# A change to a kernel

A Trainium2 kernel in Tile. Each change is traced through the code before it is run; then its result is given, and at the end why.

## The inputs

From the reference program:

~~~python
D_MODEL = 2048
BATCH = 1
SEQ = 256
DEPTH = 2
GRID_W = 64
N_MIXERS = 2
HEAD_DIM = 128
A_HEADS = 16
A_KV_HEADS = 4
ROPE_THETA = 10000.0
A_Q_BLOCK = 128
A_QKV_WIDTH = (A_HEADS + 2 * A_KV_HEADS) * HEAD_DIM
B_GROUPS = ((128, 1), (512, 4), (2048, 16))
B_HEADS_PER_GROUP = 8
B_Q_BLOCK = 64
B_WIDTH = len(B_GROUPS) * B_HEADS_PER_GROUP * HEAD_DIM
B_QKV_WIDTH = 3 * B_WIDTH
REL_BUCKETS = 32
REL_MAX_DISTANCE = 1024
D_FF = 5632
CONV_WIDTH = 3
EPS = 1e-6
NEG_INF = -1e30
N_A_LAYERS = (DEPTH + 1) // 2
N_B_LAYERS = DEPTH // 2
kernel_name = "hybrid_axial_gqa_dilated_convffn_encoder"
_drawn_inputs = setup_inputs
def setup_inputs(seed: int = 0) -> dict:
    key = jax.random.key(seed)
    ks = jax.random.split(key, 16)
    f32 = jnp.float32
    nrm = lambda k, shape, sc: jax.random.normal(k, shape, f32) * sc
    return {
        "x": jax.random.normal(ks[0], (BATCH, SEQ, D_MODEL), f32),
        "a_w_qkv": nrm(ks[1], (N_A_LAYERS, D_MODEL, A_QKV_WIDTH), D_MODEL ** -0.5),
        "a_w_o": nrm(ks[2], (N_A_LAYERS, A_HEADS * HEAD_DIM, D_MODEL), (A_HEADS * HEAD_DIM) ** -0.5),
        "a_q_gain": 1.0 + nrm(ks[3], (N_A_LAYERS, HEAD_DIM), 0.02),
        "a_k_gain": 1.0 + nrm(ks[4], (N_A_LAYERS, HEAD_DIM), 0.02),
        "b_w_qkv": nrm(ks[5], (N_B_LAYERS, D_MODEL, B_QKV_WIDTH), D_MODEL ** -0.5),
        "b_w_o": nrm(ks[6], (N_B_LAYERS, B_WIDTH, D_MODEL), B_WIDTH ** -0.5),
        "rel_bias": nrm(ks[7], (REL_BUCKETS, len(B_GROUPS) * B_HEADS_PER_GROUP), 0.5),
        "mix_norm": 1.0 + nrm(ks[8], (DEPTH, D_MODEL), 0.02),
        "ffn_norm": 1.0 + nrm(ks[9], (DEPTH, D_MODEL), 0.02),
        "w_up": nrm(ks[10], (DEPTH, D_MODEL, 2 * D_FF), D_MODEL ** -0.5),
        "conv_w": nrm(ks[11], (DEPTH, CONV_WIDTH, 2 * D_FF), CONV_WIDTH ** -0.5),
        "conv_b": nrm(ks[12], (DEPTH, 2 * D_FF), 0.01),
        "w_down": nrm(ks[13], (DEPTH, D_FF, D_MODEL), D_FF ** -0.5),
        "final_norm": 1.0 + nrm(ks[14], (D_MODEL,), 0.02),
    }
def setup_inputs(seed=0):
    import zlib
    import numpy as np
    out = dict(_drawn_inputs(seed))
    spreads = {}
    factors = {'a_q_gain': 8.0,
     'a_k_gain': 8.0,
     'mix_norm': 8.0,
     'conv_b': 5.507,
     'final_norm': 21.625,
     'ffn_norm': 4.929,
     'rel_bias': 3.565}
    for name, (base, spread) in spreads.items():
        noise = np.random.default_rng([zlib.crc32(name.encode()), seed]).standard_normal(out[name].shape)
        drawn = base * np.exp(spread * noise) if base else spread * noise
        out[name] = __import__('jax').numpy.asarray(drawn.astype(out[name].dtype))
    for name, factor in factors.items():
        out[name] = (out[name] * factor).astype(out[name].dtype)
    return out
~~~

## The kernel

This version passes the check below. Parts that the changes do not touch are left out, as marked.

~~~python
from contextlib import ExitStack
import concourse.bass as bass
import concourse.tile as tile
from concourse import mybir
from concourse._compat import with_exitstack
F32 = mybir.dt.float32
F32R = mybir.dt.float32r
AF = mybir.ActivationFunctionType
ALU = mybir.AluOpType
AX = mybir.AxisListType
P = 128
D = 2048
NT = 256
NKT = D // P
# ... lines 15 to 19 left out
NRAW, NHL = 4, 4
AHEAD = 60
# ... lines 22 to 25 left out
def tile_encoder(ctx: ExitStack, tc: tile.TileContext, x, xT, w_a, w_ao, q_gain, k_gain, w_b, w_bo,
                 rel_bias, gains, w_up, conv, w_down, final_norm, rope, ident_c, onehot, out):
    nc = tc.nc
    PS = bass.MemoryType.PSUM
    cpool = ctx.enter_context(tc.tile_pool(name="cpool", bufs=1))
    hpool = ctx.enter_context(tc.tile_pool(name="hpool", bufs=1))
    spool = ctx.enter_context(tc.tile_pool(name="spool", bufs=1))
    small = ctx.enter_context(tc.tile_pool(name="small", bufs=2))
    accp = ctx.enter_context(tc.tile_pool(name="accp", bufs=4, space=PS))
    psp = ctx.enter_context(tc.tile_pool(name="psp", bufs=4, space=PS))
    dpool = ctx.enter_context(tc.tile_pool(name="dpool", bufs=1, space=bass.MemoryType.DRAM))
    ident = cpool.tile([P, P], F32, name="ident")
    gain = cpool.tile([P, 4, NKT], F32, name="gain")
# ... lines 39 to 46 stand in the diff
    h = hpool.tile([P, 2, D], F32, name="h")
    uid = [0]
    def nm(s):
        uid[0] += 1
        return f"{s}_{uid[0]}"
    def ps_tile():
        return psp.tile([P, 512], F32, tag="ps", name=nm("ps"))
    turn = [0]
    def copy(o, i):
        turn[0] ^= 1
        if turn[0]:
            nc.scalar.activation(o, i, AF.Copy)
        else:
            nc.vector.tensor_copy(o, i)
    pending, spare, beside = [], [], []
    def start(gen):
        if next(gen, StopIteration) is not StopIteration:
            pending.append(gen)
    def step(mid=False):
        if mid:
            beside[:] = [g for g in beside if next(g, StopIteration) is not StopIteration]
            return
        while pending:
            if next(pending[0], StopIteration) is not StopIteration:
                return
            pending.pop(0)
        if spare and next(spare[0], StopIteration) is StopIteration:
            spare.pop(0)
    def drain(keep=0):
        while len(pending) > keep or beside:
# ... lines 77 to 83 stand in the diff
                raws.append(spool.tile([P, 2, 512], F32, tag="raw", name=nm("raw"), bufs=NRAW))
            w = min(w, 1024)
            r = raws[-1].rearrange("p a c -> p (a c)")
            k = i % 2 if pieces == 4 else 0
            nc.sync.dma_start(r[:, k * w:(k + 1) * w], wap[:, i * w:(i + 1) * w])
            if mid is not None:
                mid(i)
        def mms(order):
# ... lines 92 to 98 stand in the diff
                nc.tensor.matmul(accs[m], xl[:, c], wh[:, j, :], start=False, stop=sp)
        hls = []
        for s in range(2):
            wh = spool.tile([P, 2, 512], F32R, tag="wh", name=nm("wh"), bufs=NHL)
            wl = spool.tile([P, 2, 512], F32R, tag="wl", name=nm("wl"), bufs=NHL)
            r = raws[s]
            with tc.high_priority(offset=AHEAD):
                for i in range(max(pieces // 2, 1)):
                    c = slice(i, i + 1) if pieces == 4 else slice(0, 2)
                    nc.scalar.activation(wh[:, c], r[:, c], AF.Copy)
                    nc.vector.tensor_tensor(wl[:, c], r[:, c], wh[:, c].bitcast(F32), ALU.subtract)
            hls.append((wh, wl))
            if not by_m:
                for kt in (2 * s, 2 * s + 1):
                    mms([(m, kt) for m in range(2)])
                    step(kt % 2 == 0)
        if by_m:
            mms([(m, kt) for m in range(2) for kt in range(4)])
    def new_acc():
        return [accp.tile([P, 512], F32, tag="acc", name=nm("acc")) for _ in range(2)]
    def project(w, n, lhs, kgs, by_m=False):
        accs = new_acc()
        for i, kg in enumerate(kgs):
            end = i == len(kgs) - 1
            feed(accs, lhs, kg, w[n, kg], i == 0, end, by_m and end)
        return accs
    def project_last(w, n, lhs, kgs, first_done, last_done):
        accs = new_acc()
        for i, kg in enumerate(kgs[:-2]):
            feed(accs, lhs, kg, w[n, kg], i == 0, False)
        tail = []
        for kg in kgs[-2:]:
            hls = []
            for i in range(2):
                raw, wh, wl = (spool.tile([P, 2, 512], dt, tag=t, name=nm(t), bufs=b)
                               for t, dt, b in (("raw", F32, NRAW), ("wh", F32R, NHL), ("wl", F32R, NHL)))
                nc.sync.dma_start(raw.rearrange("p a c -> p (a c)"), w[n, kg][:, i * 1024:(i + 1) * 1024])
                with tc.high_priority(offset=AHEAD):
                    nc.scalar.activation(wh, raw, AF.Copy)
                    nc.vector.tensor_tensor(wl, raw, wh.bitcast(F32), ALU.subtract)
                hls.append((wh, wl))
            tail.append((kg, hls))
        def mms(o, m, cols, kg, hls, first, last):
            for kt in range(4):
                (wh, wl), j = hls[kt // 2], kt % 2
                xh, xl = lhs[4 * kg + kt][:2]
                c = slice(m * P, (m + 1) * P)
                nc.tensor.matmul(o, xh[:, c], wh[:, j, cols], start=first and kt == 0, stop=False)
                nc.tensor.matmul(o, xh[:, c], wl[:, j, cols], start=False, stop=False)
                nc.tensor.matmul(o, xl[:, c], wh[:, j, cols], start=False, stop=last and kt == 3)
        for i, (kg, hls) in enumerate(tail):
            mms(accs[0], 0, slice(0, 512), kg, hls, False, i == 1)
        first_done(accs[0])
        mms(accs[1], 1, slice(0, 512), *tail[0], False, True)
        parts = []
        for a in range(2):
            o = ps_tile()[:, :NT]
            mms(o, 1, slice(a * NT, (a + 1) * NT), *tail[1], True, True)
            parts.append(o)
        last_done(accs[1], parts)
    def project2(w, n0, n1, lhs, kgs, late, first_done, hook=None, cuts=()):
        a0, a1 = new_acc(), new_acc()
        cuts = (0, *cuts, len(kgs) - late, len(kgs))
        for c0, c1 in zip(cuts, cuts[1:]):
            part, end = range(c0, c1), c1 == len(kgs)
            if end:
                drain()
            for accs, n in ((a0, n0), (a1, n1)):
                for i in part:
                    kg = kgs[i]
                    mid = hook and hook(n == n0, kg)
                    feed(accs, lhs, kg, w[n, kg], i == 0, i == len(kgs) - 1,
                         pieces=4 if hook and i < 2 else 2 if hook else 1, mid=mid)
                if end and n == n0:
                    first_done(a0)
        return a1
    def split_in_order(hi, lo, src):
        tc.keep_in_program_order(nc.scalar.activation(hi, src, AF.Copy))
        tc.keep_in_program_order(nc.vector.tensor_tensor(lo, src, hi.bitcast(F32), ALU.subtract))
# ... lines 178 to 184 left out
        nc.scalar.activation(hi, src, AF.Copy, scale=sc)
# ... lines 186 to 188 left out
    def mm3(o, lhsT, rhs, ls, rs, start, stop):
        (lh, ll), (rh, rl) = lhsT, rhs
# ... lines 191 to 193 left out
        nc.tensor.matmul(o, lh[ls], rh[rs], start=start, stop=False)
        nc.tensor.matmul(o, lh[ls], rl[rs], start=False, stop=False)
        nc.tensor.matmul(o, ll[ls], rh[rs], start=False, stop=stop)
    def pair_tile(pool, shape, tag, bufs=1, whole=False):
        if whole:
            return pool.tile(shape, F32, tag=tag + "h", name=nm(tag), bufs=bufs), None
        return tuple(pool.tile(shape, F32R, tag=tag + c, name=nm(tag + c), bufs=bufs) for c in "hl")
    def new_hT(kt):
        t = hpool.tile([P, 2 * NT], F32R, tag=f"x{kt}", name=nm("xh"))
        return t[:, :NT], t[:, NT:], t
    def pair_slot(kt, shape, dt=F32, name="pr"):
        return hpool.tile(shape, dt, tag=f"a{kt // 2}", name=nm(name))
    def new_slots(kts):
        slots = {}
        for kt in kts[::2]:
            t = pair_slot(kt, [P, 4, NT], F32R, "a")
            for j in range(2):
                slots[kt + j] = t[:, 2 * j], t[:, 2 * j + 1]
        return slots
# ... lines 213 to 216 left out
    def quad_tile(pool, tag, bufs=1):
        return pool.tile([P, 4, 8, 32], F32, tag=tag, name=nm("quad"), bufs=bufs)
    def wide_tile(pool, tag, bufs=1):
        return pool.tile([P, 8, P], F32, tag=tag, name=nm("wide"), bufs=bufs)
    def quad_T(quad, at, src):
        nc.vector.transpose(quad[:, :, at, :], src.rearrange("p (x c t) -> p c x t", c=4, t=32))
    def quad_move(o, quad, qcs=QC):
        for q, c in qcs:
            nc.gpsimd.tensor_copy(o[32 * c:32 * c + 32, :, 32 * q:32 * q + 32],
                                  quad[32 * q:32 * q + 32, c])
    def block_T(o, s, b, g):
        rows, cols = slice(32 * g, 32 * g + 32), slice(32 * b, 32 * b + 32)
        nc.vector.transpose(o[cols].rearrange("p a (m t) -> p a m t", m=2)[:, :, :, rows],
                            s[rows].rearrange("p m (a c) -> p a m c", c=P)[:, :, :, cols])
    next_space = [None]
    def late_transpose(hT, n, g, pool, tag):
        def put(kt, src):
            hT[kt] = new_hT(kt)
# ... lines 235 to 241 stand in the diff
                    block_T(t, h[:, :, n * 512:(n + 1) * 512], b, gr)
            yield
            for j in range(4):
                put(4 * n + j, t[:, j, :])
            return
        space, quad_tag, wide_tag = next_space[0]
        src = h[:, :, n * 512:(n + 1) * 512]
        quad, o = quad_tile(space, *quad_tag), wide_tile(space, *wide_tag)
        for m in range(2):
            quad_T(quad, slice(m, 8, 2), src[:, m])
        quad_move(o, quad, BY_POOL)
        yield
        for q, c in BY_ACT:
            nc.scalar.activation(o[32 * c:32 * c + 32, :, 32 * q:32 * q + 32], quad[32 * q:32 * q + 32, c], AF.Copy)
        for q, c in BY_DVE:
            rows, cols = slice(32 * q, 32 * q + 32), slice(32 * c, 32 * c + 32)
            nc.vector.transpose(o[cols, :, rows].rearrange("p (j m) t -> p j m t", m=2),
                                src[rows].rearrange("p m (j c) -> p j m c", c=P)[:, :, :, cols])
        yield
        yield
        for j in range(4):
            if j % 2 == 0:
                yield
            put(4 * n + j, o[:, 2 * j:2 * j + 2].rearrange("p m c -> p (m c)"))
    def rsqrt_mean(dst, ss, n, eps=EPS):
        w = ss.shape[-1]
        ms = small.tile([P, w], F32, tag="ms", name=nm("ms"))
        nc.vector.tensor_scalar(ms, ss, 1.0 / n, eps, op0=ALU.mult, op1=ALU.add)
        nc.gpsimd.tensor_tensor(dst, ms, nhalf[:, :w], ALU.pow)
    warm = spool.tile([P, 2, 512], F32R, tag="wl", name="warm", bufs=NHL)
    nc.vector.memset(warm[:, 0, :].bitcast(F32), 0.0)
    wps = ps_tile()
    for _ in range(NWARM):
        nc.tensor.matmul(wps, warm[:, 0, :P], warm[:, 0, :], start=True, stop=True)
    def finish_rstd(ss):
        tot = small.tile([P, 2], F32, tag="tot", name=nm("tot"))
        nc.vector.tensor_reduce(tot, ss, axis=AX.X, op=ALU.add)
        rstd = small.tile([P, 2], F32, tag="rstd", name=nm("rstd"))
        rsqrt_mean(rstd, tot, D)
        return rstd
    def add_residual(accs, n):
        for m in range(2):
            hs = h[:, m, n * 512:(n + 1) * 512]
            nc.vector.tensor_tensor(hs, accs[m], hs, ALU.add)
# ... lines 286 to 289 left out
    def load_taps(l):
        cr = spool.tile([P, 3, P], F32, tag="cr", name=nm("cr"), bufs=1)
        cw = spool.tile([P, NROW], F32, tag="cw", name=nm("cw"), bufs=1)
# ... lines 293 to 295 left out
        def turn():
            yield
            t = ps_tile()
            for a in range(3):
                w = min(P, NROW - a * P)
                nc.tensor.transpose(t[:, a * P:a * P + w], cr[:w, a, :], ident[:w, :w])
            nc.vector.tensor_copy(cw, t[:, :NROW])
        return cw, turn()
    def evac_scaled(pool, accs, rstd, bufs=2):
        o = pool.tile([P, 2, 512], F32, tag="stg", name=nm("stg"), bufs=bufs)
        for m in range(2):
            nc.scalar.activation(o[:, m, :], accs[m], AF.Copy, scale=rstd[:, m:m + 1])
        return o
# ... lines 309 to 323 stand in the diff
            us = [fp.tile([P, 4, 2, 129], F32, name=nm("u")) for _ in range(3)]
            for u in us:
                nc.gpsimd.memset(u[:, :, 0, P:], 0.0)
            def halves(v):
                return v.rearrange("p (m t) -> p m t", m=2)
            def conv(blk):
                n, u, c = blk
# ... lines 331 to 336 left out
                for j in range(4):
                    cj = halves(c[:, j])
                    for i, o in ((0, 0), (2, 1)):
                        nc.vector.scalar_tensor_tensor(cj, halves(flat[:, j, o:o + NT])[:, ::-1], tap(n, j, i), cj,
                                                       ALU.mult, ALU.add)
                    if j == 1:
                        yield
            def turned(s, u):
                quad = quad_tile(fp, "quad", 2)
                for m in range(2):
                    quad_T(quad, slice(m, 8, 2), s[:, m])
                for q, c in QC:
                    nc.gpsimd.tensor_copy(u[32 * c:32 * c + 32, :, :, 32 * q:32 * q + 32],
                                          quad[32 * q:32 * q + 32, c].rearrange("p (j m) t -> p j m t", m=2))
            def gate_gen(accs, blk, value):
                s = evac_scaled(fp, accs, rstd, 1)
                yield
                if value is None:
# ... lines 355 to 357 left out
                with tc.issue_after(value[4].pop()):
                    turned(s, blk[1])
            def product(value):
                n, u, cv, cg, made, _, _ = value
                yield from conv((n, u, cv))
                made.append(nc.gpsimd.tensor_tensor(cv, cg, cv, ALU.mult).ins)
            def value_gen(accs, blk, gate, last):
                s = evac_scaled(fp, accs, rstd, 1)
                yield
                turned(s, blk[1])
                for _ in range(1 if last else 4):
                    yield
                yield from conv(gate)
                nc.scalar.activation(gate[2], gate[2], AF.Silu)
                if last is not None:
                    yield
                    yield from act_split(last)
# ... lines 375 to 386 stand in the diff
                yield
                yield
                yield from act_split(value)
            def next_u():
# ... lines 391 to 396 stand in the diff
                for p in range(p0, p1):
                    k0 = 4 * (p - p0)
                    slots.update(new_slots(range(k0, k0 + 4)))
                    cg = fp.tile([P, 4, NT], F32, tag="cg", name=nm("cg"))
                    cv = fp.tile([P, 4, NT], F32, tag="cv", name=nm("cv"))
                    gate, value = (p, next_u(), cg), (NPAIR + p, next_u(), cv, cg, [], slots, k0)
                    def gate_done(accs, gate=gate, last_value=last_value):
                        start(gate_gen(accs, gate, last_value))
                    if p == 0:
                        va = project2(w_up[l], 0, NPAIR, hT, kgs, 1, gate_done)
                    else:
                        gate_done(project(w_up[l], p, hT, kgs))
                        va = project(w_up[l], NPAIR + p, hT, kgs)
# ... lines 410 to 416 stand in the diff
                        for m in range(2):
                            cols = slice(n * 512, (n + 1) * 512)
# ... lines 419 to 425 stand in the diff
                        return
# ... lines 427 to 433 stand in the diff
                def root(sc, base):
                    ms = small.tile([P, 1], F32, tag="ms", name=nm("ms"))
                    nc.vector.tensor_scalar(ms, sc, 1.0 / D, base, op0=ALU.mult, op1=ALU.add)
                    r = small.tile([P, 1], F32, tag="rstd", name=nm("rstd"))
                    nc.gpsimd.tensor_tensor(r, ms, nhalf[:, :1], ALU.pow)
                    return r
                outv = out.rearrange("(p m) c -> m p c", m=2)
# ... lines 441 to 447 stand in the diff
                        nc.vector.tensor_scalar(hs, hs, r, None, op0=ALU.mult)
                def send(m, c0, c1, eng):
                    eng.dma_start(outv[m, :, c0:c1], h[:, m, c0:c1])
                def first_out(acc):
                    hs = h[:, 0, 1536:]
                    nc.vector.tensor_tensor(hs, acc, hs, ALU.add)
                    square_into(hs, ss[:, 0, 3:4])
                    r = root(ss[:, 0, 3:4], part[:, 0:1])
                    put(0, 1536, 2048, "fin", r)
# ... lines 457 to 459 left out
                    send(0, 1024, 2048, nc.sync)
                def last_out(acc, parts):
                    hs = h[:, 1, 1536:]
                    nc.vector.tensor_tensor(hs, acc, hs, ALU.add)
                    s2 = small.tile([P, 2], F32, tag="s2", name=nm("s2"), bufs=1)
                    ha, hb = hs[:, :NT], hs[:, NT:]
                    nc.vector.tensor_tensor(ha, parts[0], ha, ALU.add)
# ... lines 467 to 473 stand in the diff
                    put(1, 0, 512, "dve", r)
                    put(1, 512, 1024, "act", r)
                    send(1, 0, 512, nc.sync)
                    send(1, 512, 1024, nc.scalar)
                    put(1, 1024, 1536 + NT, "dve", r)
                    send(1, 1024, 1536, nc.sync)
                    put(1, 1536 + NT, 2048, "fin", r)
# ... lines 481 to 492 stand in the diff
        hTn, ss = {}, new_ss()
        def done(accs, n):
            add_residual(accs, n)
            sumsq_cols(ss, n, junk)
            start(late_transpose(hTn, n, g_next, pool, tag))
        done(project2(w, 0, 1, slots, kgs, late, lambda a: done(a, 0), None, cuts), 1)
        for n in (2, 3):
            done(project(w, n, slots, kgs), n)
        return hTn, ss
    def evac_split(pool, accs, rstd, whole=None):
        hi, lo = pair_tile(pool, [P, 2, 512], "v") if whole is None else (whole, None)
        for m in range(2):
            split_scaled(hi[:, m, :], lo if lo is None else lo[:, m, :], accs[m], rstd[:, m:m + 1])
        return hi, lo
    def heads_T(o, s):
        for hp in range(2):
            if hp:
                yield
            t = ps_tile()
            for j in range(2):
                for m in range(2):
                    i = 2 * hp + j
                    nc.tensor.transpose(t[:, j * NT + m * P:j * NT + (m + 1) * P],
                                        s[:, m, i * P:(i + 1) * P], ident)
            hi, lo = (v[:, 2 * hp:2 * hp + 2, :].rearrange("p a c -> p (a c)") for v in o)
            with tc.high_priority(offset=AHEAD):
                split(hi, lo, t)
    def heads_T_dve(o, s, pool, tag):
        hi, lo = o
        t = hi if lo is None else pool.tile([P, 4, NT], F32, tag=tag, name=nm("tT"))
# ... lines 523 to 527 left out
        if lo is not None:
            split(hi, lo, t)
    def mixer_a():
        with tc.tile_pool(name="apool", bufs=1) as ap:
# ... lines 532 to 538 left out
            def tables():
                nc.sync.dma_start(rp, rope)
                for i, (nme, g) in enumerate((("k", k_gain), ("q", q_gain))):
# ... lines 542 to 544 left out
                    st = ap.tile([P, 2, P], F32, name="st_" + nme)
# ... lines 546 to 553 left out
            def load_xT(n):
                xt = ap.tile([P, 4, NT], F32, tag=("qTh", "qTl", "vh", "vl")[n], name=nm("xt"))
                def load(j0, j1):
                    nc.sync.dma_start(xt[:, j0:j1, :], xT[:, 4 * n + j0:4 * n + j1, :])
                def prep(j):
                    kt = 4 * n + j
# ... lines 560 to 567 left out
                def mid(i):
# ... lines 569 to 590 left out
            def qk_post(accs, which, keep, scale=1.0, spread=False):
                s = evac_scaled(ap, accs, rstd[0], 1)
                ct, st = tabs[which]
# ... lines 594 to 596 left out
                t2 = ap.tile([P, 2, 512], F32, tag="t2", name=nm("t2"))
# ... lines 598 to 621 left out
            slots = {}
# ... lines 623 to 680 left out
            def times_v(g, i, pTs):
                at = 4 * g + i
                first = next(pTs)
# ... lines 684 to 696 left out
            def turn_pair(i, prs):
                quad = pair_slot(16 + i, [P, 4, 8, 32], name="quad")
# ... lines 699 to 702 left out
            def by_transfer(g, i, prs):
                quad = yield from turn_pair(i, prs)
# ... lines 705 to 710 left out
                o = pair_slot(20 + i, [P, 4, 8, 32], name="wide")
                for c in range(4):
                    nc.sync.dma_start(o[32 * c:32 * c + 32].rearrange("a q x t -> a q (x t)"),
                                      bass.AP(tensor=there.tensor, offset=there.offset + 256 * c,
                                              ap=[[1024, 32], [32768, 4], [1, 256]]))
                for _ in range(4 if g < 2 else 3):
                    yield
                def pTs():
                    for j in range(2):
                        pT = new_pT()
                        split_in_order(*(t.rearrange("p x (q t) -> p q x t", q=4) for t in pT),
# ... lines 722 to 724 left out
            def by_copies(g, i, prs):
                quad = yield from turn_pair(i, prs)
                o = pair_slot(20 + i, [P, 8, P], name="wide")
                quad_move(o, quad)
                for _ in range(3):
                    yield
                def pTs():
                    for j in range(2):
                        pT = new_pT()
                        split_in_order(*pT, o[:, 4 * j:4 * j + 4])
                        yield pT
                yield from times_v(g, i, pTs())
            def by_identity(g, i, prs):
                def pTs():
                    for j in range(2):
                        t = ps_tile().rearrange("p (x c) -> p x c", c=P)
                        for m in range(2):
                            for kt in range(2):
                                nc.tensor.transpose(t[:, 2 * m + kt, :], prs[j][:, m, kt * P:(kt + 1) * P], ident)
                        pT = new_pT()
                        split(*pT, t)
                        yield pT
                yield
                yield
                yield from times_v(g, i, pTs())
            for g in range(4):
# ... lines 751 to 779 stand in the diff
            next_space[0] = bp, ("stg", 2), ("vl", 1)
            drain(1)
            step()
            rstd = finish_rstd(ss_in)
            slots = {}
            kgs = list(range(4))
            btg = [bp.tile([P, 4, P], F32, name=f"btg{g}") for g in range(2)]
            def lines(first, start):
                return bass.AP(tensor=scr.tensor, offset=scr.offset + first * 1024 + start - (P - 1),
                               ap=[[1, P], [1024, 4], [1, P]])
            def biases(hf, g):
                if g == 0:
                    bt0 = bp.tile([P, 4, 2, NT], F32, tag="bt0", name=nm("bt0"))
                    for m in range(2):
                        for b in range(2):
                            rho, sig = divmod(255 + b - m, 2)
                            nc.gpsimd.dma_start(bt0[:, :, m, b * P:(b + 1) * P],
                                                lines(4 * hf, 1023 - sig * 256 - rho))
                    return [bt0[:, i].rearrange("p m (b c) -> p m b c", b=2)[:, :, :, ::-1] for i in range(4)]
                bt = btg[g - 1]
                nc.gpsimd.dma_start(bt, lines(8 * g + 4 * hf, 1023 - 256 * (g + 1) - 127))
# ... lines 801 to 803 left out
            for hf in range(2):
# ... lines 805 to 814 left out
                def s_gen(g, accs, kT, bts, nmx=nmx, lsum=lsum, nmv=nmv, probs=probs, e=e):
                    qs = evac_scaled(bp, accs, rstd)
                    qT = pair_tile(bp, [P, 4, NT], "qT", 1, g > 0)
# ... lines 818 to 861 left out
                def value_stage(hf=hf, probs=probs, e=e, vs=vs):
# ... lines 863 to 912 left out
                    for n in range(2):
                        quad = new_quad()
# ... lines 915 to 919 left out
                    for n in (2, 3):
                        i = 2 * (n - 2)
                        quad = new_quad()
# ... lines 923 to 968 left out
def _constants():
# ... lines 970 to 979 left out
    oh = np.zeros((P, 1024), np.float32)
# ... lines 981 to 988 left out
    return rope, np.eye(P, dtype=np.float32), oh
# ... lines 990 to 992 left out
def kernel(**inputs):
# ... lines 994 to 998 left out
    rope, eye, oh = _constants()
# ... lines 1000 to 1024 left out
    for name, v in ins:
        v = np.ascontiguousarray(v)
        arrays[f"in_{name}_dram"] = v
        args.append(nc.dram_tensor(f"in_{name}_dram", v.shape, mybir.dt.from_np(v.dtype), kind="ExternalInput").ap())
    args.append(nc.dram_tensor("out_0_dram", (NT, D), F32, kind="ExternalOutput").ap())
# ... lines 1030 to 1033 left out
~~~

## The check

Each version is built for the chip and then run in the instruction-level simulator with its race detector on. The run must end, and the outputs must be finite and agree with the reference within bounds. A version can fail by a data race, a semaphore race, a deadlock, NaN or inf, wrong values, a read of memory that it has not written, or a refusal by the build. The simulator fills memory that was never written with NaN and refuses most reads of bytes that still belong to an earlier tile. Tile gives a tile its slot at its first write; tiles of one tag take their slots in the order in which the code first writes them, while other ready work may be reordered; a deadlock over slots is found when the kernel is built.

## Change 1, to the kernel above

~~~diff
--- before.py
+++ after.py
@@ -39,8 +39,6 @@
     nhalf = cpool.tile([P, 8], F32, name="nhalf")
     act0 = cpool.tile([P, 8], F32, name="act0")
     nc.gpsimd.memset(nhalf, -0.5)
-    ones = cpool.tile([P, P], F32, name="ones")
-    nc.gpsimd.memset(ones, 1.0)
     nc.scalar.dma_start(gain, gains)
     nc.scalar.activation(act0, nhalf, AF.Copy)
     nc.gpsimd.dma_start(ident, ident_c)
@@ -77,7 +75,7 @@
             step(True)
             if len(pending) > keep:
                 step()
-    def feed(accs, lhs, kg, wap, first, last, by_m=False, pieces=1, mid=None):
+    def feed(accs, lhs, kg, wap, first, last, by_m=False, pieces=1, mid=None, begun=()):
         raws, w = [], 2048 // pieces
         for i in range(max(pieces, 2)):
             if pieces < 4 or i % 2 == 0:
@@ -92,7 +90,7 @@
             for m, kt in order:
                 (wh, wl), j = hls[kt // 2], kt % 2
                 xh, xl = lhs[4 * kg + kt][:2]
-                st, sp = first and kt == 0, last and kt == 3
+                st, sp = first and kt == 0 and m not in begun, last and kt == 3
                 c = slice(m * P, (m + 1) * P)
                 nc.tensor.matmul(accs[m], xh[:, c], wh[:, j, :], start=st, stop=False)
                 nc.tensor.matmul(accs[m], xh[:, c], wl[:, j, :], start=False, stop=False)
@@ -235,7 +233,7 @@
             split_scaled(*hT[kt][:2], src, gain[:, g, kt:kt + 1])
         yield
         if n < 3:
-            t = pool.tile([P, 4, NT], F32, tag=tag, name=nm("tT"))
+            t = pool.tile([P, 4, NT], F32, tag=tag, name=nm("tT"), bufs=1)
             for b in range(4):
                 yield
                 for gr in range(4):
@@ -309,15 +307,19 @@
     def ffn(l, hT, ss_in, cw, g_next, last, side=None):
         with tc.tile_pool(name=nm("fpool"), bufs=1) as fp:
             junk = junk_of(fp)
-            next_space[0] = fp, ("quad", 2), ("tT", 1)
+            next_space[0] = fp, ("quad", 2), ("cv", 1)
             drain(1)
             step()
             rstd = finish_rstd(ss_in)
             part = small.tile([P, 2], F32, tag="part", name=nm("part"), bufs=1)
             hTn, ss = {}, new_ss()
-            if last:
-                fin = fp.tile([P, D], F32, name="fin")
-                nc.gpsimd.dma_start(fin, final_norm.partition_broadcast(P))
+            fins = []
+            def fin(c0, c1):
+                return fins[c0 // 512][:, c0 % 512:(c1 - 1) % 512 + 1]
+            def load_fin():
+                for n in range(4):
+                    fins.append(hpool.tile([P, 512], F32, tag=f"x{n}", name=nm("fin")))
+                    nc.gpsimd.dma_start(fins[n], final_norm[n * 512:(n + 1) * 512].partition_broadcast(P))
             def tap(n, j, i):
                 k = 16 * n + 4 * (0, 2, 1, 3)[i] + j
                 return cw[:, k:k + 1]
@@ -375,12 +377,103 @@
             def act_split(value):
                 slots, k0 = value[5:]
                 cv = value[2]
+                if k0 // 4 in fast:
+                    slots[-1 - k0 // 4] = combined(cv, k0)
+                    yield
+                    return
                 for j in range(4):
                     hi, lo = slots[k0 + j]
                     tc.keep_in_program_order(nc.scalar.activation(hi, cv[:, j, :], AF.Copy))
                     nc.vector.tensor_tensor(lo, cv[:, j, :], hi.bitcast(F32), ALU.subtract)
                     if j == 1:
                         yield
+            def combined(cv, k0):
+                v = cv.rearrange("p (b j) (m t) -> p b j m t", b=2, m=2)
+                st = fp.tile([P, 4, 2, P], F32, tag="sum", name=nm("st"), bufs=3)
+                a11, a21, a12, a22 = v[:, 0, :, 0], v[:, 0, :, 1], v[:, 1, :, 0], v[:, 1, :, 1]
+                for o, x, y in ((0, a21, a22), (2, a21, a11), (1, a11, st[:, 0]), (3, a12, st[:, 1])):
+                    nc.vector.tensor_tensor(st[:, o], x, y, ALU.subtract)
+                own = [pair_slot(k0 + 2 * i, [P, 4, 2, P], F32R, "s") for i in range(2)]
+                sx = fp.tile([P, 6, 2, P], F32R, tag="sx", name=nm("sx"), bufs=2)
+                hA, lA, hB, lB = sx[:, 0:2], sx[:, 2:4], sx[:, 4], sx[:, 5]
+                split_in_order(*own, st)
+                split_in_order(hA, lA, v[:, :, :, 0])
+                split_in_order(hB, lB, a22)
+                pick = {1: (hA[:, 0], lA[:, 0]), 2: (hA[:, 1], lA[:, 1]), 4: (hB, lB)}
+                for q, i in ((5, 0), (6, 1), (7, 2), (3, 3)):
+                    pick[q] = own[0][:, i], own[1][:, i]
+                return pick
+            def fast_unit(acc, pick, wap0, wap1, begun, first, end):
+                def load(wap, i):
+                    r = spool.tile([P, 2, 512], F32, tag="raw", name=nm("raw"), bufs=NRAW)
+                    nc.sync.dma_start(r.rearrange("p a c -> p (a c)"), wap[:, i * 1024:(i + 1) * 1024])
+                    return r
+                def new_sum():
+                    return fp.tile([P, 2, 512], F32, tag="sum", name=nm("sum"), bufs=3)
+                b11, b12, b22, b21 = load(wap0, 0), load(wap1, 0), load(wap1, 1), load(wap0, 1)
+                with tc.high_priority(offset=2 * AHEAD):
+                    t1 = new_sum()
+                    nc.gpsimd.tensor_tensor(t1, b11, b12, ALU.add)
+                    nc.vector.tensor_tensor(b12, b12, b22, ALU.add)
+                    t2 = new_sum()
+                    nc.vector.tensor_tensor(t2, b11, b12, ALU.add)
+                    t4 = new_sum()
+                    nc.gpsimd.tensor_tensor(t4, t2, b21, ALU.add)
+                for i, (q, r) in enumerate(((1, b11), (2, b21), (5, t1), (3, b22), (7, b12), (6, t2), (4, t4))):
+                    wh = spool.tile([P, 2, 512], F32R, tag="wh", name=nm("wh"), bufs=NHL)
+                    wl = spool.tile([P, 2, 512], F32R, tag="wl", name=nm("wl"), bufs=NHL)
+                    with tc.high_priority(offset=AHEAD):
+                        nc.scalar.activation(wh, r, AF.Copy)
+                        nc.vector.tensor_tensor(wl, r, wh.bitcast(F32), ALU.subtract)
+                    xh, xl = pick[q]
+                    for j in range(2):
+                        st = q not in begun and j == 0
+                        sp = q in end and j == 1
+                        nc.tensor.matmul(acc[q], xh[:, j], wh[:, j], start=st, stop=False)
+                        nc.tensor.matmul(acc[q], xh[:, j], wl[:, j], start=False, stop=False)
+                        nc.tensor.matmul(acc[q], xl[:, j], wh[:, j], start=False, stop=sp)
+                    begun.add(q)
+                    step(i % 2 == 0)
+            def fold(acc, n0, n1):
+                def hs(m, n):
+                    return h[:, m, n * 512:(n + 1) * 512]
+                tt, pool = nc.vector.tensor_tensor, nc.gpsimd.tensor_tensor
+                one, two = (fp.tile([P, 2, 512], F32, tag="quad", name=nm("fold"), bufs=2) for _ in range(2))
+                a, v, w, c = one[:, 0], one[:, 1], two[:, 0], two[:, 1]
+                nc.scalar.activation(a, acc[1], AF.Copy)
+                tt(v, acc[6], a, ALU.subtract)
+                pool(hs(0, n0), hs(0, n0), a, ALU.add)
+                tt(w, acc[7], v, ALU.add)
+                tt(c, acc[5], v, ALU.add)
+                pool(hs(0, n1), hs(0, n1), c, ALU.add)
+                tt(v, acc[5], w, ALU.add)
+                pool(hs(1, n0), hs(1, n0), w, ALU.subtract)
+                pool(hs(1, n1), hs(1, n1), v, ALU.add)
+            def fast_accs():
+                (a2, a4), (a3, a8) = new_acc(), new_acc()
+                acc = {q: ps_tile() for q in (1, 5, 6, 7)}
+                acc.update({2: a2, 3: a3, 4: a4, 8: a8})
+                return acc
+            def pair(wd, ns, lhs, order, done):
+                acc, begun = fast_accs(), set()
+                sides = [acc[2], acc[4]], [acc[3], acc[8]]
+                fasts = [kg for kg, side in order if side is None]
+                for i, (kg, side) in enumerate(order):
+                    if kg == order[-1][0] and not any(k == kg for k, _ in order[:i]):
+                        drain()
+                    if side is None:
+                        fast_unit(acc, lhs[-1 - kg], wd[ns[0], kg], wd[ns[1], kg], begun, kg == fasts[0],
+                                  (1, 5, 6, 7) if kg == fasts[-1] else ())
+                        if kg == fasts[-1]:
+                            fold(acc, *ns)
+                        continue
+                    mine = ((2, 4), (3, 8))[side]
+                    end = not any(s == side for _, s in order[i + 1:])
+                    feed(sides[side], lhs, kg, wd[ns[side], kg], not begun.issuperset(mine), end,
+                         begun=[m for m in range(2) if mine[m] in begun])
+                    begun.update(mine)
+                    if end:
+                        done(sides[side], ns[side])
             def flush(value):
                 yield
                 yield from product(value)
@@ -391,6 +484,7 @@
                 us.append(us.pop(0))
                 return us[0]
             kgs = list(range(4))
+            fast = (0, 2)
             for hf, (p0, p1) in enumerate(HALVES):
                 slots = {}
                 last_value = None
@@ -410,7 +504,7 @@
                     start(value_gen(va, value, gate, last_value))
                     last_value = value
                     if p == 1 and side is not None:
-                        spare.append(side())
+                        spare.append(side(fp))
                 start(flush(last_value))
                 def done(accs, n):
                     if hf == 1 and last:
@@ -419,7 +513,7 @@
                             hs = h[:, m, cols]
                             nc.vector.tensor_tensor(hs, accs[m], hs, ALU.add)
                             nc.scalar.activation(junk(), hs, AF.Square, accum_out=ss[:, m, n:n + 1])
-                            nc.gpsimd.tensor_tensor(hs, hs, fin[:, cols], ALU.mult)
+                            nc.gpsimd.tensor_tensor(hs, hs, fin(n * 512, (n + 1) * 512), ALU.mult)
                         if n == 2:
                             nc.vector.tensor_reduce(part, ss[:, :, :3], axis=AX.X, op=ALU.add)
                             nc.vector.tensor_scalar(part, part, 1.0 / D, EPS, op0=ALU.mult, op1=ALU.add)
@@ -427,7 +521,7 @@
                     add_residual(accs, n)
                     if hf == 1:
                         sumsq_cols(ss, n, junk)
-                        start(late_transpose(hTn, n, g_next, fp, "tT"))
+                        start(late_transpose(hTn, n, g_next, fp, "cg"))
                 def square_into(hs, sc):
                     nc.vector.scalar_tensor_tensor(junk()[:, :hs.shape[-1]], hs, 1.0, hs, ALU.mult, ALU.mult,
                                                    accum_out=sc)
@@ -441,7 +535,7 @@
                 def put(m, c0, c1, how, r):
                     hs = h[:, m, c0:c1]
                     if how == "fin":
-                        nc.vector.scalar_tensor_tensor(hs, hs, r, fin[:, c0:c1], ALU.mult, ALU.mult)
+                        nc.vector.scalar_tensor_tensor(hs, hs, r, fin(c0, c1), ALU.mult, ALU.mult)
                     elif how == "act":
                         nc.scalar.activation(hs, hs, AF.Copy, scale=r)
                     else:
@@ -467,7 +561,7 @@
                     square_into(ha, s2[:, 0:1])
                     base = small.tile([P, 1], F32, tag="base", name=nm("base"), bufs=1)
                     nc.vector.tensor_scalar(base, s2[:, 0:1], 1.0 / D, part[:, 1:2], op0=ALU.mult, op1=ALU.add)
-                    nc.gpsimd.tensor_tensor(ha, ha, fin[:, 1536:1536 + NT], ALU.mult)
+                    nc.gpsimd.tensor_tensor(ha, ha, fin(1536, 1536 + NT), ALU.mult)
                     nc.vector.tensor_tensor(hb, parts[1], hb, ALU.add)
                     square_into(hb, s2[:, 1:2])
                     r = root(s2[:, 1:2], base)
@@ -481,12 +575,36 @@
                     send(1, 1536, 2048, nc.sync)
                 np_ = p1 - p0
                 wd = w_down[l][:, p0:p1]
-                done(project2(wd, 0, 1, slots, list(range(np_)), 1, lambda a: done(a, 0)), 1)
-                for n in (2, 3):
-                    if last and hf == 1 and n == 3:
-                        project_last(wd, n, slots, list(range(np_)), first_out, last_out)
+                if last and hf == 1:
+                    load_fin()
+                for n0, n1 in ((0, 1), (2, 3)):
+                    if last and hf == 1 and n0 == 2:
+                        acc, begun = {q: ps_tile() for q in (1, 5, 6, 7)}, set()
+                        (acc[2], acc[4]), (acc[3], _) = new_acc(), new_acc()
+                        for kg in fast:
+                            fast_unit(acc, slots[-1 - kg], wd[n0, kg], wd[n1, kg], begun, kg == fast[0],
+                                      range(1, 8) if kg == fast[-1] else ())
+                        fold(acc, n0, n1)
+                        for q, m, n in ((2, 0, n0), (3, 0, n1), (4, 1, n0)):
+                            hs = h[:, m, n * 512:(n + 1) * 512]
+                            nc.vector.tensor_tensor(hs, acc[q], hs, ALU.add)
+                        rest = [kg for kg in range(np_) if kg not in fast]
+                        done(project(wd, n0, slots, rest), n0)
+                        project_last(wd, n1, slots, rest, first_out, last_out)
                     else:
-                        done(project(wd, n, slots, list(range(np_))), n)
+                        rest = [kg for kg in range(np_) if kg not in fast]
+                        order = [(rest[0], 0), (rest[0], 1)]
+                        if hf == 1 and n0 == 2:
+                            order.pop()
+                        for i, kg in enumerate(rest[1:]):
+                            if i < len(fast):
+                                order.append((fast[i], None))
+                            order.append((kg, 0))
+                            if hf == 0 or n0 == 0:
+                                order.append((kg, 1))
+                        if hf == 1 and n0 == 2:
+                            order += [(kg, 1) for kg in rest]
+                        pair(wd, (n0, n1), slots, order, done)
             assert not spare
         return hTn, ss
     def out_proj(w, slots, kgs, late, g_next, junk, pool, tag, cuts=()):
@@ -751,29 +869,27 @@
                 start(attend(g, project(w_a, g, hT, kgs)))
             return *out_proj(w_ao, slots, kgs, 1, 1, junk, ap, "t2", (2,)), cw
     scr = dpool.tile([24, 1024], F32, name="scr")
-    def bias_lines():
-        with tc.tile_pool(name="lpool", bufs=1) as lp:
-            oc = lp.tile([P, 1024], F32, name="oc")
-            nc.gpsimd.dma_start(oc, onehot)
-            oh = lp.tile([P, 1024], F32R, name="oh")
-            rb = lp.tile([P, 24], F32, name="rb")
-            nc.gpsimd.memset(rb, 0.0)
-            nc.gpsimd.memset(rb[32:33, :], -1e30)
-            nc.gpsimd.dma_start(rb[:32, :], rel_bias)
-            nc.gpsimd.tensor_copy(oh, oc)
-            rh, rl = (lp.tile([P, 24], F32R, name=t) for t in ("rh", "rl"))
-            nc.gpsimd.tensor_copy(rh, rb)
-            nc.gpsimd.tensor_tensor(rl, rb, rh.bitcast(F32), ALU.subtract)
-            ln = lp.tile([P, 1024], F32, name="ln")
-            for c in range(2):
-                for _ in range(2):
-                    yield
-                t = ps_tile()
-                for part in (rh, rl):
-                    nc.tensor.matmul(t[:24, :], part, oh[:, c * 512:(c + 1) * 512], start=part is rh, stop=part is rl)
-                nc.vector.tensor_copy(ln[:24, (1 - c) * 512:(2 - c) * 512][:, ::-1], t[:24, :])
-            yield
-            nc.gpsimd.dma_start(scr, ln[:24, :])
+    def bias_lines(lp):
+        oc, oh, ln = (lp.tile([P, 1024], dt, tag="sum", name=nm(t), bufs=3)
+                      for t, dt in (("oc", F32), ("oh", F32R), ("ln", F32)))
+        nc.gpsimd.dma_start(oc, onehot)
+        rb = lp.tile([P, 24], F32, name="rb")
+        nc.gpsimd.memset(rb, 0.0)
+        nc.gpsimd.memset(rb[32:33, :], -1e30)
+        nc.gpsimd.dma_start(rb[:32, :], rel_bias)
+        nc.gpsimd.tensor_copy(oh, oc)
+        rh, rl = (lp.tile([P, 24], F32R, name=t) for t in ("rh", "rl"))
+        nc.gpsimd.tensor_copy(rh, rb)
+        nc.gpsimd.tensor_tensor(rl, rb, rh.bitcast(F32), ALU.subtract)
+        for c in range(2):
+            for _ in range(2):
+                yield
+            t = ps_tile()
+            for part in (rh, rl):
+                nc.tensor.matmul(t[:24, :], part, oh[:, c * 512:(c + 1) * 512], start=part is rh, stop=part is rl)
+            nc.vector.tensor_copy(ln[:24, (1 - c) * 512:(2 - c) * 512][:, ::-1], t[:24, :])
+        yield
+        nc.gpsimd.dma_start(scr, ln[:24, :])
     def mixer_b(hT, ss_in):
         with tc.tile_pool(name="bpool", bufs=1) as bp:
             junk = junk_of(bp)
~~~

### Trace

1. Hunks in order.
 - `ones` leaves cpool, 512 B per partition.
 - `feed` gains `begun`, which masks `start` per m.
 - `late_transpose` sets `bufs=1`; its tag in `ffn` changes from "tT" to "cg".
 - `next_space` uses tag "cv".
 - `fin` [P, D] becomes four [P, 512] tiles on hpool tags x0..x3.
 - `act_split` branches for kg 0 and 2 into `combined`, with tags "sum" (3), "sx" (2) and a{k}.
 - `fast_unit`, `fold`, `fast_accs` and `pair` are new. They use raw, wh, wl, "sum", "quad" and all eight PSUM banks.
 - `side(fp)` passes the pool; `bias_lines` takes its three large tiles from "sum".
 - The down projection is reordered.

2. Is the seven-product algebra right? `combined` gives st0=a21-a22, st1=a11-st0, st2=a21-a11, st3=a12-st1. The weights give t1=b11+b12, b12'=b12+b22, t2=b11+b12', t4=t2+b21.
 - P5+P6-P1 = a11·b12+a11·b22+(a22-a21)·b22. Adding P3=st3·b22 leaves a11·b12+a12·b22, which is block (0, n1).
 - Adding P7=(a21-a11)(b12+b22) to the first sum instead leaves a21·b12+a22·b22, which is block (1, n1).
 - w=P7+P6-P1 = -a21·b11+a22·t2, so P4-w = a21·b11+a22·b21, block (1, n0). `fold` subtracts w there.
 - P1+P2 is block (0, n0).
 Every sign agrees.

3. Do the blocks carry those meanings? `"p (b j) (m t) -> p b j m t"` puts the K pair in b and the token half in m, so `v[:, 0, :, 1]` is a21, shaped [P,2,128]. `b11, b12, b22, b21 = load(wap0, 0), load(wap1, 0), load(wap1, 1), load(wap0, 1)` takes 1024 columns each, two kt of 512. `hA[:, 1]` is a12 for q=2, and `own` index 3 is st3 for q=3. Each `xh[:, j]` is [P,128] against `wh[:, j]` [P,512], one bank. These match.

4. The in-place `tensor_tensor(b12, b12, b22)` follows the gpsimd read of b12 for t1. Both name the same tile, so Tile records a write-after-read dependency. q=7 reads the new b12 and nothing needs the old one later.

5. Accumulation flags. Take six blocks: rest=[1,3,4,5], order (1,0),(1,1),(0,None),(3,0),(3,1),(2,None),(4,0),(4,1),(5,0),(5,1). The first feeds start banks 2,4 and 3,8. Fast unit 0 starts 1,5,7,6 only, because 2,3,4 are in `begun`. Unit 2 continues everything and stops 1,5,6,7.
 For five blocks, hf 1 and n0=2 in the non-last layer: (1,0),(0,None),(3,0),(2,None),(4,0),(1,1),(3,1),(4,1). Bank 3 is started in fast unit 0. At (1,1), `begun.issuperset((3, 8))` is false, so first is True and `begun=[0]`: m=0 continues and m=1 starts bank 8. No started sum is cleared, and every accumulator owns its bank.

6. Is `fold` ahead of `done` where squares are taken? `fold` runs at kg 2, before the final feed of either side in every order. In the last branch, `fold` and the adds of acc 2,3,4 precede `done(..., n0)`. Block (1, n1) is complete from 1,5,6,7 there, then `project` and `project_last` over rest [1,3,4] add the remainder. `project_last` has `kgs[:-2]`=[1], so the start happens in `feed` with `i == 0`. No K block is lost or counted twice.

7. Are the left operands written before they are read in code order? `slots[-1 - k0 // 4]` for kg 2 is set in the value generator of the following pair, well before the down projection. kg 3 is first fed after two feeds and one fast unit, 4+3=7 non-mid steps; the old code had 6. kg 4 in six blocks comes after 8+6=14 steps against the old 8. The final kg triggers `drain()`. The operands arrive no later than before.

8. `late_transpose` for n=2 with tag "cg" in the non-last layer: started at `done`, its generator needs six steps, and the three side-1 feeds give exactly 3·2=6. It finishes before fp closes. Its "cg" tile waits for the reads of n=1's transpose tile, which were drained earlier.

9. Slots. Sequence in "sum" with bias_lines: oc, oh, st, ln. ln takes oc's buffer after `tensor_copy(oh, oc)`, whatever the interleaving with st. In `fast_unit`, t1,t2,t4 fill three; the next t1 waits on the q=5 split, which waits on nothing newer. Four raws equal NRAW; b11 frees after its split and the sums. wh/wl recycle after earlier matmuls. "sx" holds kg 0 and kg 2 in two buffers; hf 1 rewrites them after hf 0's pairs were issued. `new_slots` for fast kgs leaves handles unwritten, and those take no slot. Could the ps tile of bias_lines block inside `pair`? It would wait for `fold`, whose matmuls do not need it. No cycle appears.

10. PSUM: four "acc" plus four "ps" is eight banks. The last branch writes three acc tiles, then `project` needs two; the second waits for the h add of acc 2. `fold` gives gpsimd SBUF operands only, and each DVE op has one PSUM input. Legal.

11. `fin`: (1536,2048) gives tile 3, 0:512; (1536,1792) gives 0:256; (1792,2048) gives 256:512. `load_fin` is issued after all up-projection reads of x0..x3, and the last layer makes no new hT. Its DMAs wait for those earlier matmuls.

12. Space, since fp grows. fp: us 12384, stg 4096, quad 8192, cg+cv 8192, sum 12288, sx 12288 = 57440, plus rb/rh/rl 3·96=288. spool: 3·16384 + cr 1536 + cw about 1408 = 52096. hpool: h 16384 + x 32768 + a0..a11 49152 = 98304. cpool as printed about 832. The sum is 208960 against about 212,800, leaving about 3,800 B for small and junk. Their definitions are partly left out; a 2048 B junk and a few hundred bytes of small tiles would fit. The margin is thin, within the left-out lines.

13. Removed `ones`: no printed line reads it. Left-out lines cannot be checked.

14. Weighing: algebra, flags, ordering and slots close. The riskiest new access is the shared bank 3 with bank 8 not begun, closed by `begun=[m for m in range(2) if mine[m] in begun]`. Residual risks are space and a slot cycle. The forecast is a pass.

Verdict before the run: it passes the check (chance of passing: 80 in 100).

### Result

The version passed the check.

## Why change 1 passed

A near version read memory that it had not written, or went out of bounds:

~~~text
RuntimeError: Attempt to read data for psum tensor acc_1524_8196 (id: 138) accessed memory that's potentially conflicting with
  - acc_1430_7713 (line 116, id: 130)
~~~

From that version to this one:

~~~diff
--- before.py
+++ after.py
@@ -76,5 +76,5 @@
             if len(pending) > keep:
                 step()
-    def feed(accs, lhs, kg, wap, first, last, by_m=False, pieces=1, mid=None):
+    def feed(accs, lhs, kg, wap, first, last, by_m=False, pieces=1, mid=None, begun=()):
         raws, w = [], 2048 // pieces
         for i in range(max(pieces, 2)):
@@ -91,5 +91,5 @@
                 (wh, wl), j = hls[kt // 2], kt % 2
                 xh, xl = lhs[4 * kg + kt][:2]
-                st, sp = first and kt == 0, last and kt == 3
+                st, sp = first and kt == 0 and m not in begun, last and kt == 3
                 c = slice(m * P, (m + 1) * P)
                 nc.tensor.matmul(accs[m], xh[:, c], wh[:, j, :], start=st, stop=False)
@@ -470,5 +470,6 @@
                     mine = ((2, 4), (3, 8))[side]
                     end = not any(s == side for _, s in order[i + 1:])
-                    feed(sides[side], lhs, kg, wd[ns[side], kg], mine[0] not in begun, end)
+                    feed(sides[side], lhs, kg, wd[ns[side], kg], not begun.issuperset(mine), end,
+                         begun=[m for m in range(2) if mine[m] in begun])
                     begun.update(mine)
                     if end:
~~~

The fragile place is the five-block pair for `n0 == 2` with `hf == 1`, in the layer that is not last. `order.pop()` removes the early side-1 feed, so the order is (1,0), (0,None), (3,0), (2,None), (4,0), (1,1), (3,1), (4,1).

Fast unit 0 has already started product 3, but nothing has written product 8. Side 1 uses both, through `((2, 4), (3, 8))[side]`, so its two halves need different start flags.

The near version passed `mine[0] not in begun`. That is False because 3 is begun, so the accumulator of 8 got its first matmul without `start`. Its bank still carried an earlier acc tile's written bits. The message reports just this: an acc tile read in conflict with an older acc tile. It does not name product 8, but in every printed order the differing lines change only one start flag, that of product 8 at (1,1), and with it the version passes.

This version passes `not begun.issuperset(mine)`, True here, and `begun=[0]`. The test `m not in begun` then starts 8 while 3 keeps the sum from both fast units.

The deciding rule is the PSUM page's: a matmul without the first flag adds wherever the bit is set, and the first flag clears the bits of its bank and quadrants. The message shows that the simulator refuses that read. On a chip the near version would likely add stale data (not run).

The trace in hindsight. Step 5 decided it: it walked the popped order and found 3 started, 8 not, and `begun=[0]`. One claim in step 9 is false, without effect on the verdict.

Recounted and confirmed: 7 against 6 steps before kg 3, 14 against 8 before kg 4, six steps for the late transpose, and 208960 bytes leaving about 3,800.

Step 12 rested on left-out lines (`cw` width, junk, small), as did the block counts six and five. In step 9, the sequence "oc, oh, st, ln" omits kg 0's `st`: `step` advances `spare` only once `pending` is empty, so the value generator of `p == 1` has already written that `st` through `act_split` before `oc` is written. `ln` then takes `oc`'s buffer only if kg 2's `st` comes before it, and otherwise that of kg 0's `st`, so "whatever the interleaving" is false. Its closing of the ps tile question was brief. The result settles that the build fits and finds no slot cycle, and that the values agree in the simulator. It settles nothing about the chip.

To carry over. When several matmul paths share a set of PSUM accumulators, each of which owns its bank, keep the start decision per accumulator, and walk each block order, above all one that drops or moves a feed, to see that every accumulator's first matmul carries `start` and no later one of the same sum does.
